# A change to a kernel

A Trainium2 kernel in Tile. Each change is traced through the code before it is run; then its result is given, and at the end why.

## The inputs

From the reference program:

~~~python
D_MODEL = 1024
BATCH = 1
SEQ = 1024
DEPTH = 1
HYENA_WIDTH = D_MODEL // 2
ATTN_WIDTH = D_MODEL - HYENA_WIDTH
ATTN_HEAD_DIM = 64
ATTN_HEADS = ATTN_WIDTH // (2 * ATTN_HEAD_DIM)
IN_WIDTH = 3 * HYENA_WIDTH + 3 * ATTN_WIDTH
FILTER_EMB_DIM = 33
FILTER_ORDER = 64
FILTER_TARGET = 1e-2
FILTER_FAST_DECAY_PCT = 0.3
FILTER_SLOW_DECAY_PCT = 1.5
D_FF = 4 * D_MODEL
ROPE_THETA = 10000.0
Q_BLOCK = 128
NORM_EPS = 1e-6
SUBLN_EPS = 1e-5
kernel_name = 'hybrid_hyena_diffattn_encoder_block'
F32 = jnp.float32
_first_inputs = setup_inputs
_narrow_inputs = setup_inputs
~~~

The reference program's inputs, by name, type and shape:

~~~text
x: float32 [1, 1024, 1024]
attn_pre_gain: float32 [1, 1024]
attn_post_gain: float32 [1, 1024]
w_in: float32 [1, 1024, 3072]
conv_w: float32 [1, 3, 1536]
conv_b: float32 [1, 1536]
filt_w1: float32 [1, 33, 64]
filt_b1: float32 [1, 64]
filt_w2: float32 [1, 64, 64]
filt_b2: float32 [1, 64]
filt_w3: float32 [1, 64, 64]
filt_b3: float32 [1, 64]
filt_w4: float32 [1, 64, 1024]
filt_freq: float32 [1, 64]
filt_bias: float32 [1, 512]
lam_q1: float32 [1, 64]
lam_k1: float32 [1, 64]
lam_q2: float32 [1, 64]
lam_k2: float32 [1, 64]
subln_gain: float32 [1, 128]
w_out: float32 [1, 1024, 1024]
mlp_pre_gain: float32 [1, 1024]
mlp_post_gain: float32 [1, 1024]
w_up: float32 [1, 1024, 4096]
w_down: float32 [1, 4096, 1024]
~~~

## The kernel

This version passes the check below. Parts that the changes do not touch are left out, as marked.

~~~python
import math
from contextlib import ExitStack
import concourse.bass as bass
import concourse.tile as tile
from concourse import mybir
from concourse.masks import make_identity
from concourse._compat import with_exitstack
F32 = mybir.dt.float32
F32R = mybir.dt.float32r
I32 = mybir.dt.int32
AF = mybir.ActivationFunctionType
ALU = mybir.AluOpType
AX = mybir.AxisListType
PSUM = bass.MemoryType.PSUM
P = 128
D = 1024
L = 1024
KT = D // P
HW = 512
NH = 4
DH = 64
NF = 32
EPS = 1e-6
SUB_EPS = 1e-5
DEPTH = 1
MIX0 = (0,)
MIX = (1, 2)
HP = 100
ORDER = (4, 8, "mlp", 5, 9, "s0", 6, 10, "s1", 7, 11)
LAG = 2
STK = 2
SPLIT = 0
VSTEP = {i: (2 * i, 2 * i + 1) for i in range(4)}
PSTEP = (6, 8, 10, 12, 14, 16, 18, 20)
LAG2 = 4
LAM_INIT = 0.8 - 0.6 * math.exp(0.0)
MAGIC = 12582912.0
PI_LO = 3.1415925
# ... lines 39 to 42 left out
def encoder_block(ctx, tc, a, out):
    nc = tc.nc
    mm = nc.tensor.matmul
    act = nc.scalar.activation
    V = nc.vector
    G = nc.gpsimd
    cp = ctx.enter_context(tc.tile_pool(name="cp", bufs=1))
    sm = ctx.enter_context(tc.tile_pool(name="sm", bufs=4))
    S = ctx.enter_context(tc.tile_pool(name="S", bufs=1))
    psum = {}
    def psum_phase(n, **bufs):
        if "ctx" in psum:
            psum["ctx"].__exit__(None, None, None)
        psum["ctx"] = tc.tile_pool(name=f"ps{n}", bufs=1, space=PSUM, reuse_waits="tile")
        psum["pool"] = psum["ctx"].__enter__()
        psum["bufs"] = bufs
    psum_phase(0, b2=2, b1=4)
    NBUF = {"A": 32, "B": 12, "W": 6, "T": 8, "U": 6}
    def slot(tag, shape, dt, name):
        return S.tile(shape, dt, tag=tag, bufs=NBUF[tag], name=name)
    def bank(name, tag="b1"):
        return psum["pool"].tile([P, 512], F32, tag=tag, bufs=psum["bufs"][tag], name=name)
    def bank2(name):
        return psum["pool"].tile([P, 1024], F32, tag="b2", bufs=psum["bufs"]["b2"], name=name)
    def f32(t):
        return t.bitcast(F32)
    def rsqrt(v, n, name):
        r = sm.tile([P, n], F32, tag="rs_r", name=name + "_r")
        h = sm.tile([P, n], F32, tag="rs_h", name=name + "_h")
        t = sm.tile([P, n], F32, tag="rs_t", name=name + "_t")
        V.tensor_scalar(out=r.bitcast(I32), in0=v.bitcast(I32), scalar1=-0.5, scalar2=1597463007.0,
                        op0=ALU.mult, op1=ALU.add)
        V.tensor_scalar(out=h, in0=v, scalar1=-0.5, scalar2=None, op0=ALU.mult)
        for _ in range(3):
            V.tensor_tensor(out=t, in0=r, in1=r, op=ALU.mult)
            V.tensor_tensor(out=t, in0=t, in1=h, op=ALU.mult)
            V.scalar_tensor_tensor(out=r, in0=t, scalar=1.5, in1=r, op0=ALU.add, op1=ALU.mult)
        return r
    def mean_rstd(ssq, n, name):
        v = sm.tile([P, n], F32, tag="rs_v", name=name + "_v")
        r = sm.tile([P, n], F32, tag="rs_r", name=name + "_r")
        t = sm.tile([P, n], F32, tag="rs_t", name=name + "_t")
        act(out=t, in_=ssq, func=AF.Sqrt, scale=1.0 / D, bias=eps_t)
        V.tensor_scalar(out=v, in0=ssq, scalar1=-0.5 / D, scalar2=-0.5 * EPS, op0=ALU.mult, op1=ALU.add)
        V.reciprocal(out=r, in_=t)
        if n == 1:
            V.scalar_tensor_tensor(out=t, in0=r, scalar=v, in1=r, op0=ALU.mult, op1=ALU.mult)
        else:
            V.tensor_tensor(out=t, in0=r, in1=r, op=ALU.mult)
            V.tensor_tensor(out=t, in0=t, in1=v, op=ALU.mult)
        V.scalar_tensor_tensor(out=r, in0=t, scalar=1.5, in1=r, op0=ALU.add, op1=ALU.mult)
        return r
    eps_t = cp.tile([P, 1], F32, name="eps_t")
    V.memset(eps_t, EPS)
    warm = cp.tile([P, 1], F32, name="warm")
    act(out=warm, in_=eps_t, func=AF.Sqrt)
    ident = cp.tile([P, P], F32, name="ident")
    make_identity(nc, ident)
    ones = cp.tile([P, 1], F32, name="ones")
    V.memset(ones, 1.0)
# ... lines 103 to 105 left out
    def load_x(i):
        xt = slot("T", [P, D], F32, f"x{i}")
        nc.sync.dma_start(out=xt, in_=xv[i // 2, i % 2])
        xs.append(xt)
    for i in range(4):
        load_x(i)
# ... lines 112 to 115 left out
    def load_rows():
        nc.sync.dma_start(out=rows[8:44], in_=a["conv_w"].rearrange("o w (k p) -> (o w k) p", p=P))
        nc.sync.dma_start(out=rows[44:56], in_=a["conv_b"].rearrange("o (k p) -> (o k) p", p=P))
        nc.sync.dma_start(out=rows[56:57], in_=a["subln_gain"])
        for n, nm in enumerate(("filt_b1", "filt_b2", "filt_b3", "filt_freq")):
            nc.sync.dma_start(out=rows[57 + n:58 + n].rearrange("o (g f) -> o g f", g=2),
                              in_=a[nm].rearrange("(o g) f -> o g f", g=1).broadcast_to([1, 2, 64]))
    cols = cp.tile([P, 64], F32, name="cols")
    sub8 = cp.tile([P, 1], F32, name="sub8")
    gcols = cp.tile([P, 8], F32, name="gcols")
    def load_cols(t, to):
        n = t.shape[0]
        colp = bank("colp")
        nc.tensor.transpose(out=colp[:, 0:n], in_=t, identity=ident[0:n, 0:n])
        V.tensor_copy(out=to, in_=colp[:, 0:n])
    def pre_gain(k):
        return gcols[:, k:k + 1]
    def conv_w(w, c):
        return cols[:, 8 + w * 12 + c:9 + w * 12 + c]
    def conv_b(c):
        return cols[:, 44 + c:45 + c]
    def col_raw(w, c, name, tag="W"):
        raw = slot(tag, [P, KT, P], F32, name + "_raw")
        nc.sync.dma_start(out=raw, in_=w.rearrange("(k p) n -> p k n", p=P)[:, :, c * P:(c + 1) * P])
        return raw
    def col_split(raw, name, tag="W"):
        return col_split_as(raw, name, tag, [P, KT, P])
    def col_split_as(raw, name, tag, shape):
        hi = slot(tag, shape, F32R, name + "_hi")
        act(out=hi, in_=raw, func=AF.Copy)
        lo = slot(tag, shape, F32R, name + "_lo")
        G.tensor_tensor(out=lo, in0=raw, in1=f32(hi), op=ALU.subtract)
        return hi, lo
    def col_weights(w, c, name, tag="W"):
        return col_split(col_raw(w, c, name, tag), name, tag)
    wcols = {}
    pj = {}
    def project_k(c, hf, k):
        if c not in pj:
            if c not in wcols:
                wcols[c] = col_weights(a["w_in"][0], c, f"wi{c}")
            pj[c] = bank2(f"pj{c}")
        hi, lo = wcols[c]
        for n, (w, s) in enumerate(((hi, 0), (hi, 1), (lo, 0))):
            mm(out=pj[c][:, hf * 512:hf * 512 + 512], lhsT=w[:, k, :], rhs=hT[k][s][hf],
               start=(k == 0 and n == 0), stop=(k == KT - 1 and n == 2))
    def project(c):
        if c not in pj:
            for hf in range(2):
                for k in range(KT):
                    project_k(c, hf, k)
        return pj[c]
    hT = [[[None, None] for _ in range(2)] for _ in range(KT)]
    ssq = cp.tile([P, 8], F32, name="ssq")
    xn = {}
    def square(i):
        xn[i] = slot("U" if i < 4 else "B", [P, D], F32, f"xn{i}")
        act(out=xn[i], in_=xs[i], func=AF.Square, accum_out=ssq[:, i:i + 1])
    def normalize(i0, n):
        r = mean_rstd(ssq[:, i0:i0 + n], n, f"n1_{i0}")
        for i in range(n):
            V.tensor_scalar(out=xn[i0 + i], in0=xs[i0 + i], scalar1=r[:, i:i + 1], scalar2=None, op0=ALU.mult)
    def norm_t(hf, k):
        tp = bank(f"n1t{hf}_{k}")
        for i in range(4):
            nc.tensor.transpose(out=tp[:, i * P:(i + 1) * P], in_=xn[4 * hf + i][:, k * P:(k + 1) * P], identity=ident)
        hi = slot("A", [P, 512], F32R, f"hT{k}_{hf}_0")
        lo = slot("A", [P, 512], F32R, f"hT{k}_{hf}_1")
        act(out=hi, in_=tp, func=AF.Identity, scale=pre_gain(k))
        V.scalar_tensor_tensor(out=lo, in0=tp, scalar=pre_gain(k), in1=f32(hi), op0=ALU.mult, op1=ALU.subtract)
        hT[k][0][hf], hT[k][1][hf] = hi, lo
    E = mybir.EngineType
    with tc.manual_schedule(engines={E.PE, E.Activation, E.DVE, E.Pool}):
# ... lines 189 to 199 left out
        wcols[4] = col_split(raws[4], "wi4")
# ... lines 201 to 227 left out
        wcols[9] = col_split(raws[9], "wi9", "B")
        for k in range(KT):
            project_k(8, 1, k)
    def short_conv(c, tag, name):
        pt = project(c)
        o = slot(tag, [P, L], F32, name)
        act(out=o, in_=pt, func=AF.Identity, scale=conv_w(1, c), bias=conv_b(c))
        for (w, od, id_, n) in ((0, 256, 0, 768), (0, 1, 768, 255), (2, 0, 256, 768), (2, 768, 1, 255)):
            V.scalar_tensor_tensor(out=o[:, od:od + n], in0=pt[:, id_:id_ + n], scalar=conv_w(w, c),
                                   in1=o[:, od:od + n], op0=ALU.mult, op1=ALU.add)
        return o
    g_dram = [[tc.dram_tile([P, 2, 512], F32, name=f"gd{u}_{m}") for m in range(2)] for u in range(4)]
    q_dram = [[tc.dram_tile([P, 2, 512], F32, name=f"pq{u}_{m}") for m in range(2)] for u in range(4)]
    fwd_cache = {}
    def load_fwd(kt, name):
        ts = []
        for j in range(4):
            t = slot("B", [P, 2, 2, 2, P], F32R, f"fw{name}{kt}_{j}")
            G.dma_start(out=t.rearrange("p a b c k -> p (a b c k)"), in_=a["c_fwd"][kt, j])
            ts.append(t)
        return ts
    def dft(pt, col, fw, cs, rhs):
        n = 0
        for rt in range(2):
            for (s, o) in ((0, 0), (0, 1), (1, 0)):
                mm(out=pt[:, col:col + 256], lhsT=fw[:, rt, cs, s, :], rhs=rhs(o, rt),
                   start=(n == 0), stop=(n == 5))
                n += 1
    def copy_bank(pt, name):
        t = slot("T", [P, 512], F32, name)
        nc.scalar.copy(out=t, in_=pt)
        return t
    def slots_of(b0, b2, b1, b3, o1, o3, name):
# ... lines 261 to 263 left out
        V.tensor_tensor(out=e[:, 0, :], in0=b0, in1=b2s, op=ALU.add)
        V.tensor_tensor(out=e[:, 1, :], in0=b0, in1=b2s, op=ALU.subtract)
        b3s = copy_bank(b3, f"b3{name}")
        V.tensor_tensor(out=o[:, 0, :], in0=b1, in1=b3s, op=ALU.add)
# ... lines 268 to 274 left out
        X = [slot("T", [P, 2, 512], F32, f"X{m}{name}") for m in range(2)]
# ... lines 276 to 279 left out
    def filter_mlp():
# ... lines 281 to 292 left out
        for n in range(3):
# ... lines 294 to 304 left out
            h = cp.tile([P, 512], F32, tag="gb2", name=f"h{n}") if n == 2 else slot("B", [P, 512], F32, f"h{n}")
            act(out=h, in_=ag, func=AF.Sin)
        h3 = h
        w4sd = cp.tile([P, 2, HW], F32, tag="gb1", name="w4sd")
        V.tensor_tensor(out=w4sd[:, 0, :], in0=w4[:, 0, :], in1=w4[:, 1, :], op=ALU.add)
        V.tensor_tensor(out=w4sd[:, 1, :], in0=w4[:, 0, :], in1=w4[:, 1, :], op=ALU.subtract)
        return h3, w4sd
    def filter_spectrum(hf):
# ... lines 313 to 334 left out
        for kt in range(2):
            fw = load_fwd(kt, f"g{hf}")
            def pair(j, cs, name):
                pt = bank(name)
                dft(pt, 0, fw[j], cs, lambda o, rt: hsd[j][o][:, rt, 0, :])
                dft(pt, 256, fw[j], 1 - cs, lambda o, rt: hsd[j][o][:, rt, 1, :])
                return pt
# ... lines 342 to 348 left out
            X = slots_of(b0, b2, b1, b3, o1, o3, nm)
            for m in range(2):
                nc.sync.dma_start(out=g_dram[2 * kt + hf][m], in_=X[m])
    def conv_unit(kt, hf, fw, uv):
        u = 2 * kt + hf
        c0 = hf * 256
        nm = f"u{hf}{kt}"
# ... lines 356 to 361 left out
        X = slots_of(bs[0], bs[2], bs[1], bs[3], None, None, nm)
        Y = []
# ... lines 364 to 379 left out
        V.tensor_tensor(out=ab[:, 0, :], in0=y0, in1=y1, op=ALU.add)
        V.tensor_tensor(out=ab[:, 1, :], in0=y2, in1=y3, op=ALU.add)
        V.tensor_tensor(out=df[:, 0, :], in0=y0, in1=y1, op=ALU.subtract)
        V.tensor_tensor(out=df[:, 1, 0:256], in0=y3[:, 256:512], in1=y2[:, 256:512], op=ALU.subtract)
        V.tensor_tensor(out=df[:, 1, 256:512], in0=y2[:, 0:256], in1=y3[:, 0:256], op=ALU.subtract)
# ... lines 385 to 417 left out
    def rotary(t, hd):
        pt = project(12 + 4 * t + hd)
        nm = f"r{t}{hd}"
# ... lines 421 to 426 left out
        V.tensor_tensor(out=x_, in0=x_, in1=rope[0], op=ALU.mult)
        V.tensor_tensor(out=y_, in0=y_, in1=rope[1], op=ALU.mult)
        V.tensor_tensor(out=x_, in0=x_, in1=y_, op=ALU.add)
        hi, lo = y_.bitcast(F32R), x_.bitcast(F32R)
        act(out=hi, in_=x_, func=AF.Copy)
        G.tensor_tensor(out=lo, in0=x_, in1=y_, op=ALU.subtract)
        nc.sync.dma_start(out=qk_dram[t][hd][0:4:3], in_=f32(hi))
        nc.sync.dma_start(out=qk_dram[t][hd][1:3], in_=f32(lo))
    fw = None
    for hd in range(NH):
        if hd % 2 == 0:
            fw = load_fwd(hd // 2, "u")
# ... lines 439 to 442 left out
    for c in range(4):
        o = short_conv(c, "U", f"x0_{c}")
        nc.sync.dma_start(out=x0_dram[c], in_=o)
    vv = {}
    def v_weights(pr):
        ws = []
        for kh in range(2):
            nm = f"wv{pr}{kh}"
            raw = slot("B", [P, 4, 256], F32, nm + "_raw")
            nc.sync.dma_start(out=raw, in_=a["w_in"][0].rearrange("(k p) n -> p k n", p=P)[:, 4 * kh:4 * kh + 4, 2560 + pr * 256:2816 + pr * 256])
            ws.append(col_split_as(raw, nm, "B", [P, 4, 256]))
        return ws
    def v_tile(pr, ws, i, pt, col):
        hf, q0 = i // 4, (i % 4) * P
        n = 0
        for k in range(KT):
            for (s, o) in ((0, 0), (1, 0), (0, 1)):
                mm(out=pt[:, col:col + 256], lhsT=hT[k][s][hf][:, q0:q0 + P], rhs=ws[k // 4][o][:, k % 4, :],
                   start=(n == 0), stop=(n == 3 * KT - 1))
                n += 1
    def v_split(pr, i, n, pt):
        if (pr, i // 4) not in vv:
            vv[pr, i // 4] = [slot("B", [P, 4, 256], F32R, f"v{pr}{i // 4}_{s}") for s in range(2)]
        dst = [t[:, i % 4:i % 4 + n, :].rearrange("p i e -> p (i e)") for t in vv[pr, i // 4]]
        act(out=dst[0], in_=pt[:, 0:256 * n], func=AF.Copy)
        V.tensor_tensor(out=dst[1], in0=pt[:, 0:256 * n], in1=f32(dst[0]), op=ALU.subtract)
    wv = [v_weights(0)]
    for i in range(0, 8, 2):
        pt = bank(f"v0_{i}")
        for e in range(2):
            v_tile(0, wv[0], i + e, pt, 256 * e)
        v_split(0, i, 2, pt)
    wv.append(v_weights(1))
    ycat = [[[None, None] for _ in range(2)] for _ in range(8)]
    def ycat_tile(c):
        for hf in range(2):
            for s in range(2):
                ycat[c][hf][s] = slot("A", [P, 512], F32R, f"yc{c}_{hf}{s}")
    inv = {}
    def inverse(j, hf):
        if hf == 0:
            for kt in range(2):
                t = slot("T", [P, 2, 2, 256], F32R, f"inv{j}{kt}")
                G.dma_start(out=t.rearrange("p s o r -> p (s o r)"), in_=a["c_inv"][kt, j])
                inv[j, kt] = t
        pqs = {}
        for kt in range(2):
            raw = slot("A", [P, 512], F32, f"pqr{j}{hf}{kt}")
            nc.sync.dma_start(out=raw, in_=q_dram[2 * kt + hf][j % 2][:, j // 2, :])
            hi = slot("A", [P, 512], F32R, f"pqh{hf}{kt}{j}")
            act(out=hi, in_=raw, func=AF.Copy)
            lo = slot("A", [P, 512], F32R, f"pql{hf}{kt}{j}")
            V.tensor_tensor(out=lo, in0=raw, in1=f32(hi), op=ALU.subtract)
            pqs[kt] = (hi, lo)
        xg = slot("A", [P, 2, 256], F32, f"xg{j}{hf}")
        for cc in range(2):
            nc.sync.dma_start(out=xg[:, cc], in_=x0_dram[2 * hf + cc][:, j * 256:j * 256 + 256])
        th, jj = j // 2, j % 2
        pt = bank(f"iv{hf}{j}", "x")
        for cc in range(2):
            n = 0
            for kt in range(2):
                for cs in range(2):
                    for (s, o) in ((0, 0), (0, 1), (1, 0)):
                        mm(out=pt[:, cc * 256:cc * 256 + 256],
                           lhsT=pqs[kt][s][:, cs * 256 + cc * P:cs * 256 + cc * P + P],
                           rhs=inv[j, kt][:, cs, o, :], start=(n == 0), stop=(n == 11))
                        n += 1
        for cc in range(2):
            c = 2 * hf + cc
            V.scalar_tensor_tensor(out=xg[:, cc, :], in0=pt[:, cc * 256:cc * 256 + 256], scalar=1.0 / 1024.0,
                                   in1=xg[:, cc, :], op0=ALU.mult, op1=ALU.mult)
            d0, d1 = (ycat[c][th][s][:, jj * 256:jj * 256 + 256] for s in range(2))
            act(out=d0, in_=xg[:, cc, :], func=AF.Copy)
            G.tensor_tensor(out=d1, in0=xg[:, cc, :], in1=f32(d0), op=ALU.subtract)
    lamv = slot("B", [P, 4, DH], F32, "lamv")
    for n, nm in enumerate(("lam_q1", "lam_k1", "lam_q2", "lam_k2")):
        nc.sync.dma_start(out=lamv[:, n, :], in_=a[nm].broadcast_to([P, DH]))
    lsum = cp.tile([P, 2], F32, name="lsum")
    lprod = slot("B", [P, 2, DH], F32, "lprod")
    for n in range(2):
        V.tensor_tensor(out=lprod[:, n, :], in0=lamv[:, 2 * n, :], in1=lamv[:, 2 * n + 1, :], op=ALU.mult)
    V.tensor_reduce(out=lsum, in_=lprod, axis=AX.X, op=ALU.add)
    lexp = cp.tile([P, 2], F32, name="lexp")
    act(out=lexp, in_=lsum, func=AF.Exp)
    nlam = cp.tile([P, 1], F32, name="nlam")
    V.tensor_tensor(out=nlam, in0=lexp[:, 1:2], in1=lexp[:, 0:1], op=ALU.subtract)
    V.tensor_scalar(out=nlam, in0=nlam, scalar1=LAM_INIT, scalar2=None, op0=ALU.subtract)
    stacks = {}
    def load_stacks(hd):
        even = hd % 2 == 0
        for c in range(2):
            q = slot("W" if even else "T", [P, L], F32R, f"stQ{hd}{c}")
            k = slot("W" if even else "B", [P, L], F32R, f"stK{hd}{c}")
            G.dma_start(out=q, in_=qk_dram[0][hd][2 * c:2 * c + 2])
            G.dma_start(out=k, in_=qk_dram[1][hd][3 * c:3 * c + 1].broadcast_to([2, DH, L]))
            stacks[hd, "Q", c], stacks[hd, "K", c] = q, k
        k = slot("W" if even else "B", [P, L], F32R, f"stk{hd}")
        G.dma_start(out=k, in_=qk_dram[1][hd][1:3])
        stacks[hd, "k"] = k
    soft = {}
    def scores(hd, qt):
        hf, q0 = qt // 4, (qt % 4) * P
        nm = f"{hd}_{qt}"
        if qt == 0:
            soft[hd, "r0"] = sm.tile([P, 8], F32, tag="r0s", name=f"r0s{hd}")
        r0 = soft[hd, "r0"][:, qt:qt + 1]
        nmax = sm.tile([P, 2], F32, tag="nmax", name="nm" + nm)
        r1 = sm.tile([P, 2], F32, tag="r1", name="r1" + nm)
        pp = []
        with tc.high_priority(offset=HP):
            for c in range(2):
                sp = bank2(f"s{c}_{nm}")
                for kh in range(2):
                    ks = slice(kh * 512, kh * 512 + 512)
                    qs = slice(hf * 512 + q0, hf * 512 + q0 + P)
                    mm(out=sp[:, ks], lhsT=stacks[hd, "Q", c][:, qs], rhs=stacks[hd, "K", c][:, ks], start=True, stop=False)
                    mm(out=sp[:, ks], lhsT=stacks[hd, "Q", c][64 * c:64 * c + 64, qs], rhs=stacks[hd, "k"][64 * c:64 * c + 64, ks],
                       start=False, stop=True)
                V.tensor_reduce(out=nmax[:, c:c + 1], in_=sp, axis=AX.X, op=ALU.max, negate=True)
                pc = slot("U", [P, L], F32, f"p{c}_{nm}")
                act(out=pc, in_=sp, func=AF.Exp, bias=nmax[:, c:c + 1], accum_out=r0 if c == 0 else r1[:, 0:1])
                pp.append(pc)
        V.reciprocal(out=r1[:, 1:2], in_=r1[:, 0:1])
        V.scalar_tensor_tensor(out=r1[:, 1:2], in0=r1[:, 1:2], scalar=nlam, in1=r0, op0=ALU.mult, op1=ALU.mult)
        soft[hd, qt] = (pp, r1)
    def mix(hd, qt):
        pp, r1 = soft[hd, qt]
        mode = MIX0[qt % len(MIX0)] if hd == 0 else MIX[qt % len(MIX)]
        if mode == 0:
            V.scalar_tensor_tensor(out=pp[0], in0=pp[1], scalar=r1[:, 1:2], in1=pp[0], op0=ALU.mult, op1=ALU.add)
        else:
            if mode == 1:
                act(out=pp[1], in_=pp[1], func=AF.Copy, scale=r1[:, 1:2])
            else:
                G.tensor_tensor(out=pp[1], in0=pp[1], in1=r1[:, 1:2].broadcast_to([P, L]), op=ALU.mult)
            G.tensor_tensor(out=pp[0], in0=pp[0], in1=pp[1], op=ALU.add)
    def weights_t(hd, qt):
        hf, qq, q2 = qt // 4, (qt // 2) % 2, qt % 2
        nm = f"{hd}_{qt}"
        pp, r1 = soft[hd, qt]
        if not SPLIT:
            mix(hd, qt)
        if qt % 2 == 0:
            soft[hd, "wt"] = [[slot("T", [P, 4, 256], F32R, f"wt{nm}{s}{g}") for s in range(2)] for g in range(2)]
        wt = soft[hd, "wt"]
        for g in range(2):
            tp = bank(f"wtp{nm}{g}", "t")
            for i in range(4):
                nc.tensor.transpose(out=tp[:, i * P:(i + 1) * P], in_=pp[0][:, (4 * g + i) * P:(4 * g + i + 1) * P], identity=ident)
            tv = tp.rearrange("p (i q) -> p i q", i=4)
            dst = [wt[g][s][:, :, q2 * P:q2 * P + P] for s in range(2)]
            act(out=dst[0], in_=tv, func=AF.Copy)
            V.tensor_tensor(out=dst[1], in0=tv, in1=f32(dst[0]), op=ALU.subtract)
        if q2 == 0:
            return
        if qt % 4 == 1:
            soft[hd, hf, "o"] = cp.tile([P, 2, 512], F32, tag=f"gb{1 + hf}", name=f"os{hd}{hf}")
        osb = soft[hd, hf, "o"]
        op = bank(f"o{hd}{hf}{qq}", "o")
        n = 0
        for k in range(8):
            for (s, o) in ((0, 0), (0, 1), (1, 0)):
                mm(out=op[:, 0:256], lhsT=vv[hd // 2, k // 4][s][:, k % 4, (hd % 2) * P:(hd % 2) * P + P], rhs=wt[k // 4][o][:, k % 4, :], start=(n == 0), stop=(n == 23))
                n += 1
        act(out=osb[:, 0, qq * 256:qq * 256 + 256], in_=op[:, 0:256], func=AF.Copy)
        act(out=osb[:, 1, qq * 256:qq * 256 + 256], in_=op[:, 0:256], func=AF.Square)
    def sublayer_norm(hd, halves):
        n = 4 * len(halves)
        nm = f"sl{hd}{halves[0]}"
        sp = bank("q" + nm, "x")
        v = sm.tile([P, n], F32, tag="rs_v", name="v" + nm)
        for h_, hf in enumerate(halves):
            osb = soft[hd, hf, "o"]
            for i in range(4):
                mm(out=sp[:, 4 * h_ + i:4 * h_ + i + 1], lhsT=osb[:, 1, i * P:(i + 1) * P], rhs=ones, start=True, stop=True)
        r0s = soft[hd, "r0"][:, 4 * halves[0]:4 * halves[0] + n]
        V.scalar_tensor_tensor(out=v, in0=r0s, scalar=SUB_EPS, in1=r0s, op0=ALU.mult, op1=ALU.mult)
        V.scalar_tensor_tensor(out=v, in0=sp[:, 0:n], scalar=1.0 / P, in1=v, op0=ALU.mult, op1=ALU.add)
        r = rsqrt(v, n, nm)
        for h_, hf in enumerate(halves):
            osb = soft[hd, hf, "o"]
            bp = bank(f"b{nm}{hf}", "x")
            for i in range(4):
                mm(out=bp[:, i * P:(i + 1) * P], lhsT=r[:, 4 * h_ + i:4 * h_ + i + 1].broadcast_to([P, P]), rhs=ident,
                   start=True, stop=True)
            V.scalar_tensor_tensor(out=osb[:, 1, :], in0=osb[:, 0, :], scalar=sub8, in1=bp, op0=ALU.mult, op1=ALU.mult)
            if hf == 0:
                ycat_tile(4 + hd)
            yd = ycat[4 + hd][hf]
            act(out=yd[0], in_=osb[:, 1, :], func=AF.Copy)
            G.tensor_tensor(out=yd[1], in0=osb[:, 1, :], in1=f32(yd[0]), op=ALU.subtract)
    wo = []
    def out_weights(k):
        tag = "BBBTUUUB"[k]
        hi = slot(tag, [P, D], F32R, f"wo_hi{k}")
        lo = slot(tag, [P, D], F32R, f"wo_lo{k}")
        for h_ in range(2):
            sl = slice(h_ * 512, h_ * 512 + 512)
            raw = sm.tile([P, 512], F32, tag="gr", bufs=2, name=f"wo_raw{k}{h_}")
            nc.sync.dma_start(out=raw, in_=a["w_out"][0, k * P:(k + 1) * P, sl])
            act(out=hi[:, sl], in_=raw, func=AF.Copy)
            G.tensor_tensor(out=lo[:, sl], in0=raw, in1=f32(hi[:, sl]), op=ALU.subtract)
        wo.append((hi, lo))
    psum_phase(1, b2=2, t=2, o=1, x=1)
    load_stacks(0)
    pieces = [(j, hf) for j in range(4) for hf in range(2)]
    todo, mixes = [], []
    for hd in range(NH):
        for qt in range(8):
            scores(hd, qt)
            if SPLIT and mixes:
                mix(*mixes.pop(0))
            if len(todo) >= DEPTH:
                weights_t(*todo.pop(0))
            todo.append((hd, qt))
            mixes.append((hd, qt))
            if hd == 0 and qt in VSTEP:
                pt = bank(f"v1_{qt}", "x")
                for n, i in enumerate(VSTEP[qt]):
                    v_tile(1, wv[1], i, pt, 256 * n)
                v_split(1, VSTEP[qt][0], len(VSTEP[qt]), pt)
            if hd == 0 and qt == 5:
                for c in range(4):
                    ycat_tile(c)
            if qt == 2 and hd > 0:
                sublayer_norm(hd - 1, (0, 1))
            if qt == 6 and hd == NH - 1:
                sublayer_norm(hd, (0,))
            if (8 * hd + qt) in PSTEP:
                inverse(*pieces.pop(0))
            if qt == STK and hd + 1 < NH:
                load_stacks(hd + 1)
            if hd == NH - 1 and qt >= 4:
                out_weights(qt - 4)
    assert not pieces
    if SPLIT:
        mix(*mixes.pop(0))
    for t_ in todo:
        weights_t(*t_)
    for k in range(4, KT):
        out_weights(k)
    sublayer_norm(NH - 1, (1,))
    gb1 = cp.tile([P, D], F32, tag="gb1", name="gb1")
    nc.sync.dma_start(out=gb1, in_=a["attn_post_gain"].broadcast_to([P, D]))
    gb2 = cp.tile([P, D], F32, tag="gb2", name="gb2")
# ... lines 689 to 692 left out
    for i in range(8):
        hf = i // 4
        q0 = (i % 4) * P
        if i % 4 == 0:
            if hf == 0:
                for pr in range(4):
                    ts = [slot("T" if pr < 3 else "B", [P, 2, 512], F32R, f"h2T{hf}{pr}{s}") for s in range(2)]
                    for e in range(2):
                        h2T[hf][2 * pr + e] = [t[:, e, :] for t in ts]
            else:
                for k in range(KT):
                    h2T[hf][k] = [slot("A", [P, 512], F32R, f"h2T{hf}{k}{s}") for s in range(2)]
        if i >= 6:
            wcols["up", i - 6] = col_weights(a["w_up"][0], i - 6, f"wu{i - 6}")
        pt = bank2(f"mix{i}")
        for c in range(8):
            for n, (s, o) in enumerate(((0, 0), (0, 1), (1, 0))):
                for mh in range(2):
                    sl = slice(mh * 512, mh * 512 + 512)
                    mm(out=pt[:, sl], lhsT=ycat[c][hf][s][:, q0:q0 + P], rhs=wo[c][o][:, sl],
                       start=(c == 0 and n == 0), stop=(c == 7 and n == 2))
        xt = slot("W", [P, D], F32, f"xr{i}")
        nc.sync.dma_start(out=xt, in_=xv[i // 2, i % 2])
        t = slot("B", [P, D], F32, f"mt{i}")
        sq = sm.tile([P, 2], F32, tag="sq", name=f"sq{i}")
        act(out=t, in_=pt, func=AF.Square, accum_out=sq[:, 0:1])
        r = mean_rstd(sq[:, 0:1], 1, f"pn{i}")
        V.tensor_tensor(out=t, in0=pt, in1=gb1, op=ALU.mult)
        V.scalar_tensor_tensor(out=xt, in0=t, scalar=r, in1=xt, op0=ALU.mult, op1=ALU.add)
        nc.sync.dma_start(out=x1_dram[i], in_=xt)
        act(out=t, in_=xt, func=AF.Square, accum_out=sq[:, 1:2])
        r = mean_rstd(sq[:, 1:2], 1, f"n2{i}")
        V.tensor_tensor(out=t, in0=xt, in1=gb2, op=ALU.mult)
        V.tensor_scalar(out=t, in0=t, scalar1=r, scalar2=None, op0=ALU.mult)
        for g in range(2):
            tp = bank(f"n2t{i}{g}")
            for k in range(4):
                nc.tensor.transpose(out=tp[:, k * P:(k + 1) * P], in_=t[:, (4 * g + k) * P:(4 * g + k + 1) * P], identity=ident)
            for k in range(4):
                tv = tp[:, k * P:(k + 1) * P]
                dst = [h2T[hf][4 * g + k][s][:, q0:q0 + P] for s in range(2)]
                act(out=dst[0], in_=tv, func=AF.Copy)
                V.tensor_tensor(out=dst[1], in0=tv, in1=f32(dst[0]), op=ALU.subtract)
    gb3 = cp.tile([P, D], F32, tag="gb1", name="gb3")
    nc.sync.dma_start(out=gb3, in_=a["mlp_post_gain"].broadcast_to([P, D]))
    yacc = [[slot("A", [P, 512], F32, f"ya{i}{mh}") for mh in range(2)] for i in range(8)]
    NC = NF // 4
    for c in range(NC):
        wd, gs = [], []
        for ft in range(4):
            f = 4 * c + ft
            hi, lo = wcols["up", f] if f < 2 else col_weights(a["w_up"][0], f, f"wu{f}")
            pt = bank2(f"up{f}")
            gt = [slot("B", [P, L], F32R, f"g{f}_{s}") for s in range(2)]
            for hf in range(2):
                sl = slice(hf * 512, hf * 512 + 512)
                for k in range(KT):
                    for n, (w, s) in enumerate(((hi, 0), (hi, 1), (lo, 0))):
                        mm(out=pt[:, sl], lhsT=w[:, k, :], rhs=h2T[hf][k][s],
                           start=(k == 0 and n == 0), stop=(k == KT - 1 and n == 2))
                gr = sm.tile([P, 512], F32, tag="gr", bufs=2, name=f"gr{f}{hf}")
                act(out=gr, in_=pt[:, sl], func=AF.Relu)
                V.tensor_tensor(out=gr, in0=pt[:, sl], in1=gr, op=ALU.mult)
                act(out=gt[0][:, sl], in_=gr, func=AF.Copy)
                V.tensor_tensor(out=gt[1][:, sl], in0=gr, in1=f32(gt[0][:, sl]), op=ALU.subtract)
            gs.append(gt)
            raw = slot("U", [P, D], F32, f"wd_raw{f}")
            nc.sync.dma_start(out=raw, in_=a["w_down"][0, f * P:(f + 1) * P, :])
            tag = "BTUU"[ft]
            wh = slot(tag, [P, D], F32R, f"wd_hi{f}")
            act(out=wh, in_=raw, func=AF.Copy)
            wl = slot(tag, [P, D], F32R, f"wd_lo{f}")
            G.tensor_tensor(out=wl, in0=raw, in1=f32(wh), op=ALU.subtract)
            wd.append((wh, wl))
        for i in range(8):
            q0 = i * P
            pd = [bank(f"dn{c}_{i}_{mh}") for mh in range(2)]
            order = [(ft, n, mh) for ft in range(4) for n in range(3) for mh in range(2)]
            if c == NC - 1 and i == 7:
                order.sort(key=lambda o_: o_[2])
            for ft, n, mh in order:
                if True:
                    s, o = ((0, 0), (0, 1), (1, 0))[n]
                    if True:
                        mm(out=pd[mh], lhsT=gs[ft][s][:, q0:q0 + P], rhs=wd[ft][o][:, mh * 512:mh * 512 + 512],
                           start=(ft == 0 and n == 0), stop=(ft == 3 and n == 2))
            for mh in range(2):
                ys = yacc[i][mh]
                if c == 0:
                    nc.scalar.copy(out=ys, in_=pd[mh])
                else:
                    V.tensor_tensor(out=ys, in0=pd[mh], in1=ys, op=ALU.add)
            if c == NC - 1:
                xt = slot("W", [P, D], F32, f"xo{i}")
                nc.sync.dma_start(out=xt, in_=x1_dram[i])
                t = slot("W", [P, D], F32, f"ot{i}")
                sq = sm.tile([P, 2], F32, tag="sq", name=f"so{i}")
                for mh in range(2):
                    act(out=t[:, mh * 512:mh * 512 + 512], in_=yacc[i][mh], func=AF.Square, accum_out=sq[:, mh:mh + 1])
                V.tensor_tensor(out=sq[:, 0:1], in0=sq[:, 0:1], in1=sq[:, 1:2], op=ALU.add)
                for mh in range(2):
                    sl = slice(mh * 512, mh * 512 + 512)
                    eng = V if i == 7 and mh == 1 else G
                    eng.tensor_tensor(out=t[:, sl], in0=yacc[i][mh], in1=gb3[:, sl], op=ALU.mult)
                r = mean_rstd(sq[:, 0:1], 1, f"on{i}")
                for mh in range(2):
                    sl = slice(mh * 512, mh * 512 + 512)
                    V.scalar_tensor_tensor(out=xt[:, sl], in0=t[:, sl], scalar=r, in1=xt[:, sl], op0=ALU.mult, op1=ALU.add)
                    nc.sync.dma_start(out=ov[i // 2, i % 2][:, sl], in_=xt[:, sl])
    psum["ctx"].__exit__(None, None, None)
def _round12(x):
    import numpy as np
    u = np.ascontiguousarray(x, np.float32).view(np.uint32).astype(np.uint64)
    u = (u + 0x7FF + ((u >> 12) & 1)) & ~np.uint64(0xFFF)
    return u.astype(np.uint32).view(np.float32)
# ... lines 808 to 817 left out
        for cs, m in enumerate((np.cos(ang), np.sin(ang))):
# ... lines 819 to 843 left out
_INS = ["x", "attn_pre_gain", "attn_post_gain", "w_in", "conv_w", "conv_b", "filt_w1", "filt_b1", "filt_w2", "filt_b2",
        "filt_w3", "filt_b3", "filt_w4", "filt_freq", "filt_bias", "lam_q1", "lam_k1", "lam_q2", "lam_k2", "subln_gain",
        "w_out", "mlp_pre_gain", "mlp_post_gain", "w_up", "w_down"]
def kernel(**inputs):
# ... lines 848 to 854 left out
    for name, v in host.items():
        arrays[f"in_{name}_dram"] = v
        args[name] = nc.dram_tensor(f"in_{name}_dram", v.shape, mybir.dt.from_np(v.dtype), kind="ExternalInput").ap()
    out = nc.dram_tensor("out_0_dram", (1, L, D), F32, kind="ExternalOutput").ap()
# ... lines 859 to 863 left out
~~~

## The check

Each version is built for the chip and then run in the instruction-level simulator with its race detector on. The run must end, and the outputs must be finite and agree with the reference within bounds. A version can fail by a data race, a semaphore race, a deadlock, NaN or inf, wrong values, a read of memory that it has not written, or a refusal by the build. The simulator fills memory that was never written with NaN and refuses most reads of bytes that still belong to an earlier tile. Tile gives a tile its slot at its first write; tiles of one tag take their slots in the order in which the code first writes them, while other ready work may be reordered; a deadlock over slots is found when the kernel is built.

## Change 1, to the kernel above

~~~diff
--- before.py
+++ after.py
@@ -28,10 +28,13 @@
 HP = 100
 ORDER = (4, 8, "mlp", 5, 9, "s0", 6, 10, "s1", 7, 11)
 LAG = 2
-STK = 2
-SPLIT = 0
+STK = 3
+LATE = 0
+WSTEP = (25, 26, 27, 28, 29)
+ET = mybir.EngineType
+MAN = {ET.PE, ET.Activation, ET.DVE, ET.Pool}
 VSTEP = {i: (2 * i, 2 * i + 1) for i in range(4)}
-PSTEP = (6, 8, 10, 12, 14, 16, 18, 20)
+PSTEP = (7, 9, 11, 13, 15, 17, 19, 21)
 LAG2 = 4
 LAM_INIT = 0.8 - 0.6 * math.exp(0.0)
 MAGIC = 12582912.0
@@ -73,10 +76,14 @@
         V.tensor_scalar(out=r.bitcast(I32), in0=v.bitcast(I32), scalar1=-0.5, scalar2=1597463007.0,
                         op0=ALU.mult, op1=ALU.add)
         V.tensor_scalar(out=h, in0=v, scalar1=-0.5, scalar2=None, op0=ALU.mult)
+        yield
         for _ in range(3):
             V.tensor_tensor(out=t, in0=r, in1=r, op=ALU.mult)
+            yield
             V.tensor_tensor(out=t, in0=t, in1=h, op=ALU.mult)
+            yield
             V.scalar_tensor_tensor(out=r, in0=t, scalar=1.5, in1=r, op0=ALU.add, op1=ALU.mult)
+            yield
         return r
     def mean_rstd(ssq, n, name):
         v = sm.tile([P, n], F32, tag="rs_v", name=name + "_v")
@@ -479,24 +486,30 @@
             for s in range(2):
                 ycat[c][hf][s] = slot("A", [P, 512], F32R, f"yc{c}_{hf}{s}")
     inv = {}
-    def inverse(j, hf):
+    pqs = {}
+    def inverse_load(j, hf):
         if hf == 0:
             for kt in range(2):
                 t = slot("T", [P, 2, 2, 256], F32R, f"inv{j}{kt}")
                 G.dma_start(out=t.rearrange("p s o r -> p (s o r)"), in_=a["c_inv"][kt, j])
                 inv[j, kt] = t
-        pqs = {}
         for kt in range(2):
             raw = slot("A", [P, 512], F32, f"pqr{j}{hf}{kt}")
             nc.sync.dma_start(out=raw, in_=q_dram[2 * kt + hf][j % 2][:, j // 2, :])
             hi = slot("A", [P, 512], F32R, f"pqh{hf}{kt}{j}")
-            act(out=hi, in_=raw, func=AF.Copy)
             lo = slot("A", [P, 512], F32R, f"pql{hf}{kt}{j}")
-            V.tensor_tensor(out=lo, in0=raw, in1=f32(hi), op=ALU.subtract)
-            pqs[kt] = (hi, lo)
+            pqs[j, hf, kt] = (hi, lo, raw)
         xg = slot("A", [P, 2, 256], F32, f"xg{j}{hf}")
         for cc in range(2):
             nc.sync.dma_start(out=xg[:, cc], in_=x0_dram[2 * hf + cc][:, j * 256:j * 256 + 256])
+        pqs[j, hf] = xg
+    def inverse_split(j, hf):
+        for kt in range(2):
+            hi, lo, raw = pqs[j, hf, kt]
+            act(out=hi, in_=raw, func=AF.Copy)
+            V.tensor_tensor(out=lo, in0=raw, in1=f32(hi), op=ALU.subtract)
+    def inverse(j, hf):
+        xg = pqs[j, hf]
         th, jj = j // 2, j % 2
         pt = bank(f"iv{hf}{j}", "x")
         for cc in range(2):
@@ -505,13 +518,14 @@
                 for cs in range(2):
                     for (s, o) in ((0, 0), (0, 1), (1, 0)):
                         mm(out=pt[:, cc * 256:cc * 256 + 256],
-                           lhsT=pqs[kt][s][:, cs * 256 + cc * P:cs * 256 + cc * P + P],
+                           lhsT=pqs[j, hf, kt][s][:, cs * 256 + cc * P:cs * 256 + cc * P + P],
                            rhs=inv[j, kt][:, cs, o, :], start=(n == 0), stop=(n == 11))
                         n += 1
         for cc in range(2):
-            c = 2 * hf + cc
             V.scalar_tensor_tensor(out=xg[:, cc, :], in0=pt[:, cc * 256:cc * 256 + 256], scalar=1.0 / 1024.0,
                                    in1=xg[:, cc, :], op0=ALU.mult, op1=ALU.mult)
+        for cc in range(2):
+            c = 2 * hf + cc
             d0, d1 = (ycat[c][th][s][:, jj * 256:jj * 256 + 256] for s in range(2))
             act(out=d0, in_=xg[:, cc, :], func=AF.Copy)
             G.tensor_tensor(out=d1, in0=xg[:, cc, :], in1=f32(d0), op=ALU.subtract)
@@ -541,69 +555,75 @@
         G.dma_start(out=k, in_=qk_dram[1][hd][1:3])
         stacks[hd, "k"] = k
     soft = {}
-    def scores(hd, qt):
+    def score(n, c):
+        hd, qt = divmod(n, 8)
         hf, q0 = qt // 4, (qt % 4) * P
         nm = f"{hd}_{qt}"
-        if qt == 0:
-            soft[hd, "r0"] = sm.tile([P, 8], F32, tag="r0s", name=f"r0s{hd}")
-        r0 = soft[hd, "r0"][:, qt:qt + 1]
-        nmax = sm.tile([P, 2], F32, tag="nmax", name="nm" + nm)
-        r1 = sm.tile([P, 2], F32, tag="r1", name="r1" + nm)
-        pp = []
-        with tc.high_priority(offset=HP):
-            for c in range(2):
-                sp = bank2(f"s{c}_{nm}")
-                for kh in range(2):
-                    ks = slice(kh * 512, kh * 512 + 512)
-                    qs = slice(hf * 512 + q0, hf * 512 + q0 + P)
-                    mm(out=sp[:, ks], lhsT=stacks[hd, "Q", c][:, qs], rhs=stacks[hd, "K", c][:, ks], start=True, stop=False)
-                    mm(out=sp[:, ks], lhsT=stacks[hd, "Q", c][64 * c:64 * c + 64, qs], rhs=stacks[hd, "k"][64 * c:64 * c + 64, ks],
-                       start=False, stop=True)
-                V.tensor_reduce(out=nmax[:, c:c + 1], in_=sp, axis=AX.X, op=ALU.max, negate=True)
-                pc = slot("U", [P, L], F32, f"p{c}_{nm}")
-                act(out=pc, in_=sp, func=AF.Exp, bias=nmax[:, c:c + 1], accum_out=r0 if c == 0 else r1[:, 0:1])
-                pp.append(pc)
+        if c == 0:
+            if qt == 0:
+                soft[hd, "r0"] = sm.tile([P, 8], F32, tag="r0s", name=f"r0s{hd}")
+            soft["m", n] = sm.tile([P, 2], F32, tag="nmax", name="nm" + nm)
+            soft["r", n] = sm.tile([P, 2], F32, tag="r1", name="r1" + nm)
+            soft["p", n] = []
+        nmax = soft["m", n]
+        sp = bank2(f"s{c}_{nm}")
+        for kh in range(2):
+            ks = slice(kh * 512, kh * 512 + 512)
+            qs = slice(hf * 512 + q0, hf * 512 + q0 + P)
+            mm(out=sp[:, ks], lhsT=stacks[hd, "Q", c][:, qs], rhs=stacks[hd, "K", c][:, ks], start=True, stop=False)
+            mm(out=sp[:, ks], lhsT=stacks[hd, "Q", c][64 * c:64 * c + 64, qs], rhs=stacks[hd, "k"][64 * c:64 * c + 64, ks],
+               start=False, stop=True)
+        V.tensor_reduce(out=nmax[:, c:c + 1], in_=sp, axis=AX.X, op=ALU.max, negate=True)
+        pc = slot("U", [P, L], F32, f"p{c}_{nm}")
+        act(out=pc, in_=sp, func=AF.Exp, bias=nmax[:, c:c + 1],
+            accum_out=soft[hd, "r0"][:, qt:qt + 1] if c == 0 else soft["r", n][:, 0:1])
+        soft["p", n].append(pc)
+    def ratio(n):
+        hd, qt = divmod(n, 8)
+        r1 = soft["r", n]
         V.reciprocal(out=r1[:, 1:2], in_=r1[:, 0:1])
-        V.scalar_tensor_tensor(out=r1[:, 1:2], in0=r1[:, 1:2], scalar=nlam, in1=r0, op0=ALU.mult, op1=ALU.mult)
-        soft[hd, qt] = (pp, r1)
-    def mix(hd, qt):
-        pp, r1 = soft[hd, qt]
-        mode = MIX0[qt % len(MIX0)] if hd == 0 else MIX[qt % len(MIX)]
-        if mode == 0:
+        V.scalar_tensor_tensor(out=r1[:, 1:2], in0=r1[:, 1:2], scalar=nlam, in1=soft[hd, "r0"][:, qt:qt + 1],
+                               op0=ALU.mult, op1=ALU.mult)
+    def mode(n):
+        return MIX0[n % len(MIX0)] if n < 8 else MIX[n % len(MIX)]
+    def mix(n):
+        pp, r1 = soft["p", n], soft["r", n]
+        if mode(n) == 0:
             V.scalar_tensor_tensor(out=pp[0], in0=pp[1], scalar=r1[:, 1:2], in1=pp[0], op0=ALU.mult, op1=ALU.add)
         else:
-            if mode == 1:
+            if mode(n) == 1:
                 act(out=pp[1], in_=pp[1], func=AF.Copy, scale=r1[:, 1:2])
             else:
                 G.tensor_tensor(out=pp[1], in0=pp[1], in1=r1[:, 1:2].broadcast_to([P, L]), op=ALU.mult)
             G.tensor_tensor(out=pp[0], in0=pp[0], in1=pp[1], op=ALU.add)
-    def weights_t(hd, qt):
-        hf, qq, q2 = qt // 4, (qt // 2) % 2, qt % 2
-        nm = f"{hd}_{qt}"
-        pp, r1 = soft[hd, qt]
-        if not SPLIT:
-            mix(hd, qt)
-        if qt % 2 == 0:
-            soft[hd, "wt"] = [[slot("T", [P, 4, 256], F32R, f"wt{nm}{s}{g}") for s in range(2)] for g in range(2)]
-        wt = soft[hd, "wt"]
+    def weights_t(n):
+        q2 = n % 2
+        if q2 == 0:
+            soft["wt", n // 2] = [[slot("T", [P, 4, 256], F32R, f"wt{n}{s}{g}") for s in range(2)] for g in range(2)]
+        wt = soft["wt", n // 2]
+        tps = []
         for g in range(2):
-            tp = bank(f"wtp{nm}{g}", "t")
+            tp = bank(f"wtp{n}{g}", "t")
             for i in range(4):
-                nc.tensor.transpose(out=tp[:, i * P:(i + 1) * P], in_=pp[0][:, (4 * g + i) * P:(4 * g + i + 1) * P], identity=ident)
-            tv = tp.rearrange("p (i q) -> p i q", i=4)
+                nc.tensor.transpose(out=tp[:, i * P:(i + 1) * P], in_=soft["p", n][0][:, (4 * g + i) * P:(4 * g + i + 1) * P], identity=ident)
+            tps.append(tp)
+        for g in range(2):
+            tv = tps[g].rearrange("p (i q) -> p i q", i=4)
             dst = [wt[g][s][:, :, q2 * P:q2 * P + P] for s in range(2)]
             act(out=dst[0], in_=tv, func=AF.Copy)
             V.tensor_tensor(out=dst[1], in0=tv, in1=f32(dst[0]), op=ALU.subtract)
-        if q2 == 0:
-            return
-        if qt % 4 == 1:
+    def values(m):
+        hd, hf, qq = m // 4, (m // 2) % 2, m % 2
+        wt = soft["wt", m]
+        if qq == 0:
             soft[hd, hf, "o"] = cp.tile([P, 2, 512], F32, tag=f"gb{1 + hf}", name=f"os{hd}{hf}")
         osb = soft[hd, hf, "o"]
         op = bank(f"o{hd}{hf}{qq}", "o")
         n = 0
         for k in range(8):
             for (s, o) in ((0, 0), (0, 1), (1, 0)):
-                mm(out=op[:, 0:256], lhsT=vv[hd // 2, k // 4][s][:, k % 4, (hd % 2) * P:(hd % 2) * P + P], rhs=wt[k // 4][o][:, k % 4, :], start=(n == 0), stop=(n == 23))
+                mm(out=op[:, 0:256], lhsT=vv[hd // 2, k // 4][s][:, k % 4, (hd % 2) * P:(hd % 2) * P + P],
+                   rhs=wt[k // 4][o][:, k % 4, :], start=(n == 0), stop=(n == 23))
                 n += 1
         act(out=osb[:, 0, qq * 256:qq * 256 + 256], in_=op[:, 0:256], func=AF.Copy)
         act(out=osb[:, 1, qq * 256:qq * 256 + 256], in_=op[:, 0:256], func=AF.Square)
@@ -618,8 +638,10 @@
                 mm(out=sp[:, 4 * h_ + i:4 * h_ + i + 1], lhsT=osb[:, 1, i * P:(i + 1) * P], rhs=ones, start=True, stop=True)
         r0s = soft[hd, "r0"][:, 4 * halves[0]:4 * halves[0] + n]
         V.scalar_tensor_tensor(out=v, in0=r0s, scalar=SUB_EPS, in1=r0s, op0=ALU.mult, op1=ALU.mult)
+        yield
         V.scalar_tensor_tensor(out=v, in0=sp[:, 0:n], scalar=1.0 / P, in1=v, op0=ALU.mult, op1=ALU.add)
-        r = rsqrt(v, n, nm)
+        yield
+        r = yield from rsqrt(v, n, nm)
         for h_, hf in enumerate(halves):
             osb = soft[hd, hf, "o"]
             bp = bank(f"b{nm}{hf}", "x")
@@ -632,57 +654,83 @@
             yd = ycat[4 + hd][hf]
             act(out=yd[0], in_=osb[:, 1, :], func=AF.Copy)
             G.tensor_tensor(out=yd[1], in0=osb[:, 1, :], in1=f32(yd[0]), op=ALU.subtract)
-    wo = []
-    def out_weights(k):
-        tag = "BBBTUUUB"[k]
-        hi = slot(tag, [P, D], F32R, f"wo_hi{k}")
-        lo = slot(tag, [P, D], F32R, f"wo_lo{k}")
+            yield
+    wo = {}
+    def out_weights(k, eng):
+        tag = "WWWBBUUU"[k]
+        wo[k] = [slot(tag, [P, D], F32R, f"wo{k}{s}") for s in range(2)]
+        hi, lo = wo[k]
         for h_ in range(2):
             sl = slice(h_ * 512, h_ * 512 + 512)
             raw = sm.tile([P, 512], F32, tag="gr", bufs=2, name=f"wo_raw{k}{h_}")
             nc.sync.dma_start(out=raw, in_=a["w_out"][0, k * P:(k + 1) * P, sl])
             act(out=hi[:, sl], in_=raw, func=AF.Copy)
-            G.tensor_tensor(out=lo[:, sl], in0=raw, in1=f32(hi[:, sl]), op=ALU.subtract)
-        wo.append((hi, lo))
+            eng.tensor_tensor(out=lo[:, sl], in0=raw, in1=f32(hi[:, sl]), op=ALU.subtract)
     psum_phase(1, b2=2, t=2, o=1, x=1)
+    pieces = [(j, hf) for j in range(4) for hf in range(2)]
+    slow = []
+    def tick(k=1):
+        for _ in range(k):
+            if slow:
+                try:
+                    next(slow[0])
+                except StopIteration:
+                    slow.pop(0)
     load_stacks(0)
-    pieces = [(j, hf) for j in range(4) for hf in range(2)]
-    todo, mixes = [], []
-    for hd in range(NH):
-        for qt in range(8):
-            scores(hd, qt)
-            if SPLIT and mixes:
-                mix(*mixes.pop(0))
-            if len(todo) >= DEPTH:
-                weights_t(*todo.pop(0))
-            todo.append((hd, qt))
-            mixes.append((hd, qt))
-            if hd == 0 and qt in VSTEP:
-                pt = bank(f"v1_{qt}", "x")
-                for n, i in enumerate(VSTEP[qt]):
-                    v_tile(1, wv[1], i, pt, 256 * n)
-                v_split(1, VSTEP[qt][0], len(VSTEP[qt]), pt)
-            if hd == 0 and qt == 5:
+    NQ = 8 * NH
+    with tc.manual_schedule(engines=MAN):
+        for n in range(NQ + 3):
+            if n < NQ:
+                score(n, 0)
+                tick()
+                score(n, 1)
+                tick()
+            if n == 32:
+                tick(20)
+            if n % 2 == 0 and n >= 4:
+                values(n // 2 - 2)
+                tick()
+            if n < NQ and not LATE:
+                ratio(n)
+                mix(n)
+            if 0 <= n - 2 < NQ:
+                weights_t(n - 2)
+                tick()
+            if n < NQ and LATE:
+                ratio(n)
+                mix(n)
+            if n < 4:
+                pt = bank(f"v1_{n}", "x")
+                for e in range(2):
+                    v_tile(1, wv[1], 2 * n + e, pt, 256 * e)
+                v_split(1, 2 * n, 2, pt)
+            if n in (STK, 8 + STK, 16 + STK):
+                load_stacks(n // 8 + 1)
+            if n == 5:
                 for c in range(4):
                     ycat_tile(c)
-            if qt == 2 and hd > 0:
-                sublayer_norm(hd - 1, (0, 1))
-            if qt == 6 and hd == NH - 1:
-                sublayer_norm(hd, (0,))
-            if (8 * hd + qt) in PSTEP:
-                inverse(*pieces.pop(0))
-            if qt == STK and hd + 1 < NH:
-                load_stacks(hd + 1)
-            if hd == NH - 1 and qt >= 4:
-                out_weights(qt - 4)
-    assert not pieces
-    if SPLIT:
-        mix(*mixes.pop(0))
-    for t_ in todo:
-        weights_t(*t_)
-    for k in range(4, KT):
-        out_weights(k)
-    sublayer_norm(NH - 1, (1,))
+            if n in PSTEP:
+                i = PSTEP.index(n)
+                if i == 0:
+                    inverse_load(*pieces[0])
+                    inverse_split(*pieces[0])
+                inverse(*pieces[i])
+            if n + 1 in PSTEP and n + 1 != PSTEP[0]:
+                inverse_split(*pieces[PSTEP.index(n + 1)])
+            if n + 2 in PSTEP and n + 2 != PSTEP[0]:
+                inverse_load(*pieces[PSTEP.index(n + 2)])
+            if n % 8 == 2 and n >= 10:
+                slow.append(sublayer_norm(n // 8 - 1, (0, 1) if n < 32 else (1,)))
+            if n == 30:
+                slow.append(sublayer_norm(NH - 1, (0,)))
+            if n in WSTEP:
+                out_weights(WSTEP.index(n), G)
+            tick()
+        values(NQ // 2 - 1)
+    for k in range(5, KT):
+        out_weights(k, V)
+    for _ in sublayer_norm(NH - 1, (1,)):
+        pass
     gb1 = cp.tile([P, D], F32, tag="gb1", name="gb1")
     nc.sync.dma_start(out=gb1, in_=a["attn_post_gain"].broadcast_to([P, D]))
     gb2 = cp.tile([P, D], F32, tag="gb2", name="gb2")
@@ -702,8 +750,8 @@
             else:
                 for k in range(KT):
                     h2T[hf][k] = [slot("A", [P, 512], F32R, f"h2T{hf}{k}{s}") for s in range(2)]
-        if i >= 6:
-            wcols["up", i - 6] = col_weights(a["w_up"][0], i - 6, f"wu{i - 6}")
+        if i == 6:
+            wcols["up", 0] = col_weights(a["w_up"][0], 0, "wu0", "B")
         pt = bank2(f"mix{i}")
         for c in range(8):
             for n, (s, o) in enumerate(((0, 0), (0, 1), (1, 0))):
@@ -711,7 +759,7 @@
                     sl = slice(mh * 512, mh * 512 + 512)
                     mm(out=pt[:, sl], lhsT=ycat[c][hf][s][:, q0:q0 + P], rhs=wo[c][o][:, sl],
                        start=(c == 0 and n == 0), stop=(c == 7 and n == 2))
-        xt = slot("W", [P, D], F32, f"xr{i}")
+        xt = slot("T", [P, D], F32, f"xr{i}")
         nc.sync.dma_start(out=xt, in_=xv[i // 2, i % 2])
         t = slot("B", [P, D], F32, f"mt{i}")
         sq = sm.tile([P, 2], F32, tag="sq", name=f"sq{i}")
@@ -741,7 +789,7 @@
         wd, gs = [], []
         for ft in range(4):
             f = 4 * c + ft
-            hi, lo = wcols["up", f] if f < 2 else col_weights(a["w_up"][0], f, f"wu{f}")
+            hi, lo = wcols["up", f] if f < 1 else col_weights(a["w_up"][0], f, f"wu{f}")
             pt = bank2(f"up{f}")
             gt = [slot("B", [P, L], F32R, f"g{f}_{s}") for s in range(2)]
             for hf in range(2):
~~~

### Trace

1. The diff in order.
 - Constants: `STK` 3, `WSTEP`, `MAN`, `PSTEP` moved by one; `LATE = 0`; `SPLIT` gone.
 - `rsqrt` gains `yield`s (tags rs_r, rs_h, rs_t).
 - `inverse` becomes `inverse_load`, `inverse_split` and `inverse` (tags A and T, bank x).
 - `scores` becomes `score` plus `ratio`; `mix` and `weights_t` take n (tags U, T, bank t); `values` is new (cp tags gb1 and gb2, bank o).
 - `sublayer_norm` is a generator (banks x, tag A).
 - `out_weights` uses tags "WWWBBUUU" and an engine argument.
 - The main loop runs n = 0..34 inside `tc.manual_schedule(engines=MAN)`, with `tick()` advancing `slow[0]`.
 - The tail: `wu0` in tag B, `xr` in tag T, only f = 0 preloaded.

2. Names. `score` fills `soft["m", n]`, `soft["r", n]`, `soft["p", n]`; `ratio`, `mix` and `weights_t` read the same keys. `soft["wt", n // 2]` is written by `weights_t` and read by `values(m)` with m = n//2. `pqs[j, hf, kt]` holds (hi, lo, raw), so `[s]` with s in 0, 1 picks hi or lo. Every `rsqrt` call is now `yield from`; only `sublayer_norm` calls it in the printed code. The names agree.

3. Tag U, 6 slots. At `score(n, ·)` the live tiles are p0 of n-2, p0 of n-1 and the new pair; p1 of n-1 ended in `mix(n-1)`. That is 4 of 6, closed by `weights_t(n - 2)` following in the same trip.

4. Tag T, 8 slots. `values(m)` runs at n = 2m+4, ahead of `weights_t(2m+2)`, which opens pair m+1; so one wt pair, 4 tiles, lives. stQ1 adds 2 from n=3. inv0 adds 2 at n=7: exactly 8. At n=9 `inverse(*pieces[1])` reads inv0 last and only then `inverse_load(*pieces[2])` opens inv1. At n=19: wt 4, inv3 2, stQ3 2, again 8. It fits.

5. Tag B, 12 slots. At n=2: vv of pair 0 (4), wv[1] hi and lo (4), vv of pair 1 (4), total 12. At n=3 `v_tile` reads wv[1] for the last time before `load_stacks(1)` adds 3: 8 + 3 = 11. At n=29: vv 4, stacks of head 3 3, wo 4, total 11. W: stacks of head 2 end at n=23 and wo0..2 take 6 from n=25. Neither is short.

6. Tag A, 32 slots. hT ends with `v_tile` at n=3. ycat takes 16 from its first writes, a piece takes 7, the following piece's raw and xg a few more, and ycat 4 another 4: about 30 at n=13. At n=21 there are at most 24 + 7. No shortage appears.

7. Bank x, one buffer. Does the norm's `sp` stay open across an `inverse`? The norm is appended at the end of n=10 and the closing `tick()` writes `sp`. Its reader, the second `V.scalar_tensor_tensor` on v, comes at the first tick of n=11, before `inverse(*pieces[2])`. `bp` is written and read within one step. Bank x is therefore free each time.

8. cp tags gb1 and gb2, pool `bufs=1`. `values` opens `os{hd}{hf}` with `tag=f"gb{1 + hf}"` when qq is 0. For m=4: hd=1, hf=0, qq=0, so os10 takes gb1 from os00. `values(n // 2 - 2)` gives m=4 at n=12. Is head 0's norm done with os00 by then?

9. Count the steps of `sublayer_norm(0, (0, 1))`. Yields 1 and 2 follow the two writes of v. `rsqrt` yields once after h and 3 × 3 = 9 times in its loop, making yields 3 to 12. The half loop starts only at the 13th `next`: half 0 in call 13, half 1 in call 14, end in call 15.

10. Count the ticks. n=10: the append precedes the last `tick()`, so call 1. n=11: after `score(11,0)`, after `score(11,1)`, after `weights_t(9)`, at the end: calls 2 to 5. n=12: two after the scores: calls 6 and 7. Then `values(4)` is written. The calls go on: 8 after `values`, 9 after `weights_t(10)`, 10 at the end; n=13 brings 11 to 14. Call 13, after `weights_t(11)` in trip 13, is where os00 is read for half 0.

11. What this means on the engines. Activation is in `MAN`, so its stream keeps code order. In trip 12 it meets `act(out=osb[:, 0, ...], in_=op[:, 0:256], func=AF.Copy)`, the first write of os10. The single gb1 slot belongs to os00 until its last accessor. Those accessors include `act(out=yd[0], in_=osb[:, 1, :], func=AF.Copy)` of call 13, an Activation instruction behind the blocked one, besides the DVE `scalar_tensor_tensor` that rewrites `osb[:, 1, :]` and Pool's subtract. The first write of os10 waits for a release that needs an instruction after it on the same stream. Per the Trainium skill's PSUM page, the ScalarE queue is strict FIFO, so the chip cannot step past it either.

12. Does anything break the cycle? `tick(20)` runs only at n == 32. `slow` is empty before n=10, so no earlier entry matters. A `bufs` argument is absent on the `os` tile. Before the change the whole norm was written at qt == 2, and the next head's os tile came later in the code, at qt 1 of `weights_t`, after it. Stretching the norm over 15 calls removed that order. The same recurs at n=20 (m=8) and n=28 (m=12), each two trips after its append.

13. Half 1: os11 opens at m=6, n=16, after call 14 in trip 13. gb2 is safe.

14. Remaining places. At n=34 `values(15)` runs, and again after the loop; the same numbers are rewritten, since wt pair 15 is still referenced. The norm appended at n=34 gets one tick and is abandoned, leaving v and `sp` written but unread; the full norm follows. These are redundant, not wrong. Tail: `xr` in T beside 6 h2T tiles leaves 2 slots; `wu0` in B with wo 4, h2T 2, mt and 3 stays within 12.

15. Left-out lines (39-42, 189-199, 689-692, the bodies of `conv_unit`, `filter_mlp`, `slots_of` and others) do not decide this. Forecast: the cycle on tag gb1 at trip 12 is certain under the fixed Activation order and is found when slots are allotted at build, ahead of any numeric result. The version is expected to deadlock.

Verdict before the run: it deadlocks (chance of passing: 4 in 100).

### Result

The version deadlocked.

~~~text
DeadlockException: Deadlock detected!
Tile wo_raw10_5117 (needed by I-5118, InstDMACopy from kernel.py::666) is waiting for a slot of tag 'gr' of pool 'sm' (bufs=2); all of that tag's slots are held by wo_raw00_5040, wo_raw01_5044.
Tile os10_4021 (needed by I-4047, InstActivation from kernel.py::628) is waiting for a slot of tag 'gb1' of pool 'cp' (bufs=1); all of that tag's slots are held by os00_3406.
Tile wtp110_4102 (needed by I-4103, InstMatmult from kernel.py::608) is waiting for a slot of tag 't' of pool 'ps1' (bufs=2); all of that tag's slots are held by wtp100_4058, wtp101_4063.
If the tiles on a line above must be live at the same time, raise bufs= for their tag or give some of them another tag.
  line 907, in kernel: with tile.TileContext(nc, schedule_with_timeline_sim=True) as tc:
~~~

## Trying a fix

Steps 8 to 12 found this fault: os10, first written in trip 12, waits for gb1, held by os00. The wo_raw10 and wtp110 lines are work stuck behind that Activation stop. The norm must finish before `values` in trips 12, 20 and 28.

~~~diff
--- before.py
+++ after.py
@@ -686,5 +686,5 @@
                 score(n, 1)
                 tick()
-            if n == 32:
+            if n % 8 == 4 or n == 32:
                 tick(20)
             if n % 2 == 0 and n >= 4:
~~~

By trip 12, 7 of the norm's 15 calls are made; `tick(20)` makes the rest before `values(4)`, so gb1 is released by earlier code. Trips 20 and 28 follow alike. No `inverse` falls in those trips, so bank x stays in turn; tag A reaches 24 + 7 = 31 of 32. A later shortage may have been hidden in the tail, whose left-out lines cannot be counted. Chance of passing: 85 in 100.

The patched version passed the check.

The run confirms the cause and that the flush clears all three trips; no shortage in the tail followed. It was not run on a chip. The patch cures the fault, giving up the spread of calls 8 to 15. "The norm must finish" is too strong: os00 is read in call 1 and last used in half 0, call 13, so call 13 before `values` would do. "31 of 32" holds in trip 20 alone: trip 12 reaches 8 + 4 + 7 = 19 and trip 28 holds 28; `ycat` later takes all 32.

## Why change 1 failed

A tile's first write waits for the last use of the tile whose slot it takes, so on an engine held to code order any such use on that engine has to be issued before that write. The check's text gives the slot at the first write, the message shows os00 still holding it, and `tc.manual_schedule(engines=MAN)` gives the code order. Before the change code order did not protect these lines: the loop stood outside `tc.manual_schedule`, where ready norm work could be ordered ahead of a waiting write.

On a chip. The build stops while the instructions are being ordered, so no program exists and nothing reaches a chip.

The trace in hindsight. The trace's forecast was right, and for the real cause: steps 8 to 11 decide it, and their count of 15 calls and trip 13 holds.

Step 12 is false in "the next head's os tile came later in the code". With `DEPTH = 1`, the old trip qt=2 called `weights_t(hd, 1)`, which opens os{hd}0, before `sublayer_norm(hd - 1, (0, 1))`. So there was no such order for the stretching to remove.

Step 6 is false in "about 30 at n=13": `ycat[c][1]` for c = 0 to 3 is first written from piece (2, 0) at n=15, so ycat 0 to 3 hold 8 slots until then, not 16.

The repeated `values(15)` and the abandoned norm of step 14 remain in the patched version, so they did no harm to the check. Step 15 set the left-out lines aside, and the run bears that out.

To carry over. When a loop moves into `tc.manual_schedule` and part of its work is spread over generator ticks, count the calls made before each first write into a tag whose slots are all held, as one earlier tile does with `bufs=1`. Check that no use of the tile whose slot is taken stands behind that write on the same engine, or waits for work that does.
